# A change to a kernel

A Trainium2 kernel in raw Bass. Each change is traced through the code before it is run; then its result is given, and at the end why.

## The inputs

From the reference program:

~~~python
D_MODEL = 1024
BATCH = 1
SEQ = 256
DEPTH = 2
MIX_WIDTH = D_MODEL
POOL_WIDTH = MIX_WIDTH // 2
POOL_WINDOWS = (2, 4, 8, 16)
N_POOL_GROUPS = len(POOL_WINDOWS)
POOL_GROUP = POOL_WIDTH // N_POOL_GROUPS
ATTN_WIDTH = MIX_WIDTH - POOL_WIDTH
HEAD_DIM = 64
N_HEADS = ATTN_WIDTH // HEAD_DIM
N_KV_HEADS = 2
GQA_GROUP = N_HEADS // N_KV_HEADS
WINDOW = 128
BLOCK = 128
Q_OFF = POOL_WIDTH
K_OFF = Q_OFF + N_HEADS * HEAD_DIM
V_OFF = K_OFF + N_KV_HEADS * HEAD_DIM
IN_WIDTH = V_OFF + N_KV_HEADS * HEAD_DIM
N_KEYS = 128
N_EXPERTS = N_KEYS * N_KEYS
PEER_HEADS = 8
PEER_TOPK = 16
D_KEY = 256
D_HALF = D_KEY // 2
PEER_CHUNK = 128
RMS_EPS = 1e-6
N_MOD = 6
GRID_W = 64
ROPE_THETA = 10000.0
EPS = 1e-6
NEG_INF = -1e30
Q_BLOCK = 128
MLA_HEADS = 4
MLA_Q_RANK = 192
MLA_KV_RANK = 128
MLA_NOPE_DIM = 64
MLA_ROPE_DIM = 32
MLA_V_DIM = 64
DIFF_HEADS = 4
DIFF_QK_DIM = 32
DIFF_V_DIM = 64
SWA_Q_HEADS = 4
SWA_KV_HEADS = 2
SWA_GROUP = SWA_Q_HEADS // SWA_KV_HEADS
SWA_HEAD_DIM = 64
def setup_inputs(seed=0):
    out = dict(first_inputs(seed))
    for name, value in second_inputs(seed + 1).items():
        if name != "x":
            out[name + "_2"] = value
    return out
def setup_inputs(seed=0):
    import zlib
    import numpy as np
    out = dict(_drawn_inputs(seed))
    spreads = {}
    factors = {'norm2_g': 3.08,
     'q_norm_g': 5.02,
     'k_norm_g': 4.904,
     'mla_q_norm_g_2': 6.429,
     'diff_lambda_q1_2': 3.85,
     'diff_lambda_k1_2': 4.184,
     'diff_lambda_q2_2': 5.688,
     'diff_lambda_k2_2': 8.0,
     'diff_subln_g_2': 2.725,
     'swa_sinks_2': 8.0,
     'attn_sinks': 5.49,
     'out_g_mla_2': 2.982}
    for name, (base, spread) in spreads.items():
        noise = np.random.default_rng([zlib.crc32(name.encode()), seed]).standard_normal(out[name].shape)
        drawn = base * np.exp(spread * noise) if base else spread * noise
        out[name] = __import__('jax').numpy.asarray(drawn.astype(out[name].dtype))
    for name, factor in factors.items():
        out[name] = (out[name] * factor).astype(out[name].dtype)
    return out
~~~

## The kernel

This version passes the check below. Parts that the changes do not touch are left out, as marked.

~~~python
import math
from contextlib import ExitStack
import numpy as np
import concourse.bass as bass
from concourse import mybir
F32 = mybir.dt.float32
I32 = mybir.dt.int32
U32 = mybir.dt.uint32
ALU = mybir.AluOpType
ACT = mybir.ActivationFunctionType
AX = mybir.AxisListType.X
L = 2
SLOTS = 11
SLOT = 2048
AHEAD = 2
WIDE = 4
BATCH = 1
LIGHT = "light"
STEPS = 50
SPARE = 3
OWN = 1
SKEW = 2
PACE = 0
PAR = 3720
TINY = -3.0e38
EPS = 1e-6
C_ID, C_ND, C_ROPE, C_IOTA, C_END = 0, 128, 640, 1024, 1040
C_SM = C_ND
P1 = dict(n1=(0, 1024), n2=(1024, 1024), ps=(2048, 512), qg=(2560, 64), kg=(2624, 64), sink=(2688, 8), mg=(2696, 1024))
P2 = dict(n1=(0, 1024), n2=(1024, 1024), q=(2048, 192), kv=(2240, 128), lam=(2368, 128), sub=(2496, 64), sink=(2560, 4),
          oa=(2564, 256), oc=(2820, 256), od=(3076, 256))
X_CQ, X_CKV, X_KR, X_BQ, X_BV, X_SQ, X_SK, X_SV, X_NQ, X_NK, X_NV = 0, 192, 320, 352, 864, 1120, 1376, 1504, 1632, 1888, 2144
class Token:
    def __init__(self, sem, value=None):
        self.sem, self.value, self.used = sem, value, False
class Engine:
    def __init__(self, sem, chained=False):
        self.sem, self.items, self.chained, self.last = sem, [], chained, None
    def __call__(self, waits, fn):
        tok = Token(self.sem)
        self.items.append((flat([waits, self.last]), fn, tok, None))
        if self.chained:
            self.last = tok
        return tok
    def dma(self, waits, fn, sem, value):
        tok = Token(sem, value)
        self.items.append((flat(waits), fn, None, sem))
        return tok
    def number(self):
        n = 0
        for _, _, tok, _ in self.items:
            if tok is not None and tok.used:
                n += 1
                tok.value = n
    def emit(self, eng):
        seen = {}
        for waits, fn, tok, sem in self.items:
            for w in waits:
                if seen.get(id(w.sem), 0) < w.value:
                    seen[id(w.sem)] = w.value
                    eng.wait_ge(w.sem, w.value)
            ins = fn(eng)
            if sem is not None:
                ins.then_inc(sem, 16)
            elif tok is not None and tok.used:
                ins.then_inc(tok.sem, 1)
def flat(waits):
    out = []
    for w in waits:
        if isinstance(w, (list, tuple)):
            out += flat(w)
        elif w is not None:
            w.used = True
            out.append(w)
    return out
def bc(ap, shape):
    return ap.to_broadcast(shape)
def build(nc, I, out):
    with ExitStack() as ctx:
        def sb(name, n, dt=F32):
            return ctx.enter_context(nc.sbuf_tensor(name, [128, n], dt))
        def sem(name):
            return ctx.enter_context(nc.semaphore(name))
        X = sb("X", 2048)[:, :].rearrange("p (t d) -> p t d", t=2)
        MOD = sb("MOD", 5120)[:, :]
        G2 = sb("G2", 2048)[:, :]
        PARB = sb("PARB", PAR)[:, :]
        HT = sb("HT", 2048)[:, :].rearrange("p (c s) -> p c s", c=8)
        H = sb("H", 2048)[:, :].rearrange("p (t d) -> p t d", t=2)
        PRJ = sb("PRJ", 2560)[:, :]
        QK = sb("QK", 6144)[:, :]
        CST = sb("CST", C_END)[:, :]
        ONES = sb("ONES", 128)[:, :]
        ACC = sb("ACC", 1024)[:, :].rearrange("p (b n) -> p b n", b=2)
        DG = sb("DG", 4 * 128)[:, :].rearrange("p (b n) -> p b n", b=4)
        CREP = DG[:, 0:3, :]
        SC = sb("SC", 512)[:, :]
        GATE = sb("GATE", 256)[:, :]
        AV = sb("AV", 256)[:, :]
        EID = sb("EID", 256, I32)[:, :]
        TV = sb("TV", 2 * 64)[:, :]
        TI = sb("TI", 2 * 64, U32)[:, :]
        TC = sb("TC", 256)[:, :]
        RNG = sb("RNG", SLOTS * SLOT)[:, :]
        PS = ctx.enter_context(nc.psum_tensor("PS", [128, 8, 512], F32))
        pe, act, dve, pool, sp = (Engine(sem("s_" + n), n in ("act", "dve")) for n in ("pe", "act", "dve", "pool", "sp"))
        ld = [sem(f"ld{u}") for u in range(SLOTS)]
        ga = [sem(f"ga{u}") for u in range(SLOTS)]
        s_par, s_mod, s_x, s_out = sem("s_par"), sem("s_mod"), sem("s_x"), sem("s_out")
        s_md, s_row = sem("s_md"), sem("s_row")
        ident = CST[:, C_ID:C_ID + 128]
        JVS = [QK[:, 5120:6144]]
        slots = dict(free=[(u, []) for u in range(SLOTS)], n={})
        class Item:
            def __init__(self):
                self.u, self.waits = slots["free"].pop(0)
                self.ap = RNG[:, self.u * SLOT:(self.u + 1) * SLOT]
            def count(self, sem):
                slots["n"][id(sem)] = slots["n"].get(id(sem), 0) + 16
                return sem, slots["n"][id(sem)]
            def release(self, *toks):
                slots["free"].append((self.u, list(toks)))
        def load(src, n):
            it = Item()
            dst = it.ap[:, 0:n]
            it.tok = sp.dma(it.waits, lambda e: e.dma_start(dst, src), *it.count(ld[it.u]))
            it.ap = dst
            return it
        def stream(srcs):
            todo, under = list(srcs), []
            while todo or under:
                while todo and len(under) < 1 + AHEAD:
                    under.append(load(*todo.pop(0)))
                yield under.pop(0)
        bank = dict(free=[[] for _ in range(8)], next=0, pair=0, pairs=(2,))
        def single():
            b = 4 + bank["next"] % 4
            bank["next"] += 1
            return b, bank["free"][b]
        turn = dict(n=0, sc=0)
        def evac(dst, src, waits, scale=1.0):
            turn["n"] += 1
            if turn["n"] % 2:
                return act(waits, lambda e: e.activation(dst, src, ACT.Copy, scale=scale))
            if scale == 1.0:
                return dve(waits, lambda e: e.tensor_copy(dst, src))
            return dve(waits, lambda e: e.tensor_scalar(dst, src, scale, None, ALU.mult))
        def scratch(n):
            if turn["sc"] % 512 + n > 512:
                turn["sc"] += 512 - turn["sc"] % 512
            c = turn["sc"] % 512
            turn["sc"] += n
            return SC[:, c:c + n]
        def tt(dst, a, b, op, waits):
            return dve(waits, lambda e: e.tensor_tensor(dst, a, b, op))
        def stt(dst, a, s, b, op0, op1, waits):
            return dve(waits, lambda e: e.scalar_tensor_tensor(out=dst, in0=a, scalar=s, in1=b, op0=op0, op1=op1))
        def ts(dst, a, s1, s2, op0, op1, waits):
            if op1 is None:
                return dve(waits, lambda e: e.tensor_scalar(dst, a, s1, None, op0))
            return dve(waits, lambda e: e.tensor_scalar(dst, a, s1, s2, op0, op1))
        def mm(dst, a, b, start, stop_, waits=()):
            return pe(waits, lambda e: e.matmul(dst, a, b, start=start, stop=stop_))
        t_cst = sp.dma([], lambda e: e.dma_start(CST, I["cst"]), s_x, 16)
        COND = scratch(24)
        t_c = sp.dma([t_cst], lambda e: e.dma_start(COND[:, 0:8], I["cT"]), s_x, 32)
        t_x = sp.dma([t_c], lambda e: e.dma_start(X, I["x"].rearrange("(t p) d -> p t d", p=128)), s_x, 48)
        EPSC = sb("EPSC", 1)[:, :]
        SKB = sb("SKB", 256)[:, :]
        BB = ACC.rearrange("p b n -> p (b n)")
        s_bb = sem("s_bb")
        s_sm = sem("s_sm")
        s_row2 = [sem("s_row0"), sem("s_row1")]
        s_sk = sem("s_sk")
        t_one = dve([], lambda e: e.memset(ONES, 1.0))
        t_eps = dve([], lambda e: e.memset(EPSC, EPS))
        k1 = act([t_c], lambda e: e.activation(COND[:, 8:16], COND[:, 0:8], ACT.Exp, scale=-1.0))
        k1 = ts(COND[:, 8:16], COND[:, 8:16], 1.0, None, ALU.add, None, [k1])
        k1 = dve([k1], lambda e: e.reciprocal(COND[:, 8:16], COND[:, 8:16]))
        t_cond = tt(COND[:, 16:24], COND[:, 0:8], COND[:, 8:16], ALU.mult, [k1])
        t_rep = None
        for k in range(3):
            src = COND[:, 21 + k:22 + k]
            dst = CREP[:, k, :]
            t_rep = dve([t_cond], lambda e, dst=dst, src=src: e.tensor_copy(dst, bc(src, [128, 128])))
        st = dict(x=[[t_x], [t_x]], par=[], mod=[], ht=[], h=[[], []], prj=[], qa=[], qb=[], grp=[[], []], acc=[[], []],
                  npar=0, nmod=0, row=[[], []], gi=0, dg=[[] for _ in range(4)], dn=0, tv=[[], []], tn=0)
        def load_par(src, n):
            st["npar"] += 16
            t = sp.dma(st["par"], lambda e: e.dma_start(PARB[:, 0:n], src.partition_broadcast(128)), s_par, st["npar"])
            st["par"] = []
            return t
        def ada(l):
            if l == 0:
                tb = sp.dma([], lambda e: e.dma_start(MOD, I["bada"][0][0:5120].partition_broadcast(128)), s_mod, 16)
                tb2 = sp.dma([tb], lambda e: e.dma_start(G2[:, 0:1024], I["bada"][0][5120:6144].partition_broadcast(128)),
                             s_mod, 32)
            else:
                tb2 = None
            ws = stream([(I["wada"][l * 24 + b], 2048) for b in range(24)])
            done = []
            for b in range(24):
                w = next(ws)
                wv = w.ap.rearrange("p (k n) -> p k n", k=8)
                a = ACC[:, b % 2, 0:256]
                t = ts(a, wv[:, 0, :], COND[:, 16:17], None, ALU.mult, None, [w.tok, t_cond, st["acc"][b % 2]])
                for k in range(1, 5):
                    t = stt(a, wv[:, k, :], COND[:, 16 + k:17 + k], a, ALU.mult, ALU.add, [t])
                yield
                bk, fr = single()
                for k in range(3):
                    mm(PS[:, bk, 0:256], CREP[:, k, :], wv[:, 5 + k, :], k == 0, False, [w.tok, t_rep, fr])
                p = mm(PS[:, bk, 0:256], ONES, a, False, True, [t, t_one])
                w.release(p, t)
                st["acc"][b % 2] = [p]
                yield
                if l == 0:
                    m = MOD[:, b * 256:(b + 1) * 256] if b < 20 else G2[:, (b - 20) * 256:(b - 19) * 256]
                    t = tt(m, PS[:, bk, 0:256], m, ALU.add, [p, tb2])
                else:
                    m = ACC[0:1, b % 2, 256:512]
                    t = act([p, st["row"][b % 2]], lambda e, m=m, bk=bk: e.activation(m, PS[0:1, bk, 0:256], ACT.Copy))
                    dr = I["modd"][0:1, b * 256:(b + 1) * 256]
                    d = sp.dma([t], lambda e, m=m, dr=dr: e.dma_start(dr, m), s_row2[b % 2], 16 * (b // 2 + 1))
                    st["row"][b % 2] = [d]
                bank["free"][bk] = [t]
            st["ada"] = [t] if l == 0 else st["row"][0] + st["row"][1]
        def rstd(srcs, D, waits):
            n = len(srcs)
# ... lines 230 to 255 left out
        def norm(g, b, waits):
            s, ts_ = rstd([X[:, 0, :], X[:, 1, :]], 1024.0, [st["x"][0], st["x"][1]])
            hs = []
            for t in range(2):
                k = stt(H[:, t, :], X[:, t, :], s[:, t:t + 1], g, ALU.mult, ALU.mult, [ts_, waits, st["h"][t]])
                if b is not None:
                    k = tt(H[:, t, :], H[:, t, :], b, ALU.add, [k])
                hs.append(k)
            toks, last = transpose_tm(H, HT, hs, st["ht"])
            st["ht"] = []
            st["h"] = [[last], [last]]
            return toks, hs
        def tokens_by(hT, w, width, t, k8, waits, fr, bk):
            wv = w.ap.rearrange("p (k n) -> p k n", k=k8)
            for k in range(k8):
                p = mm(PS[:, bk, 0:width], hT[:, k, t * 128:(t + 1) * 128], wv[:, k, :], k == 0, k == k8 - 1,
                       [w.tok, waits, fr])
            return p
        def residual(items, hT, waits):
            for j, w in enumerate(items):
                for t in range(2):
                    bk, fr = single()
                    p = tokens_by(hT, w, 256, t, 8, waits, fr, bk)
                    xs = X[:, t, j * 256:(j + 1) * 256]
                    v = tt(xs, PS[:, bk, 0:256], xs, ALU.add, [p, st["x"][t]])
                    bank["free"][bk] = [v]
                    st["x"][t] = [v]
                w.release(p)
            st["ht"] = [p]
# ... lines 285 to 297 left out
        def group(t, maps, keys, scale, waits, Y, ycol, res, bias=None, sink=None, lam=None):
            n, it = len(maps), Item()
            nk = keys // 128
            P = it.ap[:, 0:1024].rearrange("p (i k) -> p i k", i=4)[:, 0:n, 0:keys]
            PT = it.ap[:, 1024:2048]
# ... lines 303 to 309 left out
            src, ready, pfree = sc, p, it.waits
            if bias is not None:
                ready = bias(P, sc, [p, pfree])
                src, pfree = P, []
# ... lines 314 to 316 left out
            k = dve([ready], lambda e: e.reduce_max(mx, src, AX))
            if sink is not None:
                k = tt(mx, mx, sink, ALU.max, [k])
            k = ts(ng, mx, -scale, None, ALU.mult, None, [k])
            for i in range(n):
                a = act([k, pfree], lambda e, i=i: e.activation(P[:, i, :], src[:, i, :], ACT.Exp, bias=ng[:, i:i + 1],
                                                                scale=scale, accum_out=rs[:, i:i + 1]))
            if bias is None:
                bank["free"][b0] = bank["free"][b0 + 1] = [a]
            if sink is not None:
                k = tt(mx, sink, mx, ALU.subtract, [k])
                e1 = act([k], lambda e: e.activation(mx, mx, ACT.Exp))
            yield
            ls = a
            if sink is not None:
                ls = tt(rs, rs, mx, ALU.add, [e1, a])
            r = dve([ls], lambda e: e.reciprocal(rd, rs))
            no, PO = n, P
            if lam is not None:
                no = n // 2
                k = r
# ... lines 338 to 364 left out
            o = PS[:, bk, 0:no * 64]
            if lam is not None:
                v = dve([p, st["yfree"]], lambda e: e.tensor_copy(Y[:, t, ycol:ycol + no * 64], o))
            else:
# ... lines 369 to 372 left out
            res.append((v, p))
        def overlapped(gens, wide=2):
            live, todo = [], list(gens)
            while live or todo:
                if todo and len(live) < wide:
                    live.append(todo.pop(0))
                for g in list(live):
                    if next(g, 0) == 0:
                        live.remove(g)
                yield
        def advance(gen):
            for _ in range(3):
                if next(gen, None) is not LIGHT:
                    return
        def after(ready, gen):
            while not ready():
                yield
            yield from gen
        def run(gen):
            for _ in gen:
                pass
# ... lines 394 to 396 left out
        JS = QK[:, 2048:3072]
        JD = QK[:, 3072:4096]
        HALF = QK[:, 4096:4608].rearrange("p (b i s) -> p b i s", b=2, i=2)
        S = QK[:, 4608:5120].rearrange("p (b i s) -> p b i s", b=2, i=2)
        st.update(kt=[[], []], qt=[], pl=[], half=[[], []], s=[[], []], pj=[[], []], hfree=[[], []], htf=[[], []])
        st.update(eid=[[], []])
        def norm1t(t, g, b, waits):
            s, tr = rstd([X[:, t, :]], 1024.0, [st["x"][t]])
            yield
            k = stt(H[:, t, :], X[:, t, :], s[:, 0:1], g, ALU.mult, ALU.mult, [tr, waits, st["hfree"][t]])
            hs = tt(H[:, t, :], H[:, t, :], b, ALU.add, [k])
            yield
            yield from transposed(t, hs)
        def transposed(t, hs):
# ... lines 411 to 424 left out
            st["hready"], st["htready"] = hs, out
        def mix(l, t, tk):
            c = lambda k: PARB[:, P1[k][0]:P1[k][0] + P1[k][1]]
            sh1, sc1, g1, sh2, sc2 = (MOD[:, i * 1024:(i + 1) * 1024] for i in range(5))
            if t == 0:
# ... lines 430 to 432 left out
                if l > 0:
                    t1 = sp.dma([st["ada"], st["modf"]], lambda e: e.dma_start(
                        MOD, I["modd"][0, 0:5120].partition_broadcast(128)), s_md, 16)
                    t2 = sp.dma([t1], lambda e: e.dma_start(
                        G2[:, 1024:2048], I["modd"][0, 5120:6144].partition_broadcast(128)), s_md, 32)
                    t3 = t2
                    for a0 in range(0, 6144, 1024):
# ... lines 440 to 444 left out
                        yield
                    st["ada"] = st["bf"]
                m1 = stt(sc1, sc1, 1.0, c("n1"), ALU.add, ALU.mult, [st["ada"], tp])
                m2 = stt(sc2, sc2, 1.0, c("n2"), ALU.add, ALU.mult, [st["ada"], tp])
                st["m"] = [m1, m2, tp]
                st["tp"] = tp
# ... lines 451 to 511 left out
                def bias(P, sc, waits, hg=hg, nd=nd):
                    for i in range(4):
                        k = stt(P[:, i, :], nd[:, 0:(t + 1) * 128], 2.0 ** -(hg * 4 + i + 1), sc[:, i, :],
                                ALU.mult, ALU.add, waits)
                    return k
# ... lines 517 to 595 left out
        def vmax(dst, src, waits):
            return dve(waits, lambda e: e.max(dst, src))
        def vindex(dst, top, src, waits):
            return dve(waits, lambda e: e.max_index(dst, top, src))
        def vreplace(dst, top, src, waits):
            return dve(waits, lambda e: e.match_replace(dst, top, src, TINY))
        def topk(t, h, S, ready, tk):
# ... lines 603 to 633 left out
            JF = JS[:, 256:288]
# ... lines 635 to 650 left out
            tk.append((c6, g))
        st.update(h2=[[], []], gate=[[], []], ada=[], modf=[], bf=[])
        def experts(l, t, tk, own, behind):
            owed, done = 0.0, 0
# ... lines 655 to 671 left out
            for b in range(128 // BATCH):
# ... lines 673 to 690 left out
                pend.append((its, j1 + b * BATCH))
                if len(pend) > SKEW:
                    k, p, lt = finish(*pend.pop(0))
                if len(tk) < 8:
                    for _ in range(OWN):
                        advance(own)
                if len(tk) == 8:
                    run(own)
                if len(tk) == 8 and behind is not None:
                    owed += max(0.0, (STEPS - done) / max(1, 128 // BATCH - SPARE - b))
                    while owed >= 1:
                        owed -= 1
# ... lines 703 to 707 left out
            for hf in range(2):
                xs = X[:, t, hf * 512:(hf + 1) * 512]
                k2 = tt(JD[:, 0:512], PS[:, hf, :], g2[:, hf * 512:(hf + 1) * 512], ALU.mult, [p, st["ada"]])
                v = tt(xs, JD[:, 0:512], xs, ALU.add, [k2, st["x"][t]])
                bank["free"][hf] = [v]
# ... lines 713 to 716 left out
        def rope(dst, src, n, half, tab, tmp, waits):
            cc = tab[:, 0:2 * half].rearrange("p (a b) -> p a b", a=2)
            ss = tab[:, 2 * half:4 * half].rearrange("p (a b) -> p a b", a=2)
            for z in range(2):
                c = bc(cc[:, z, :].unsqueeze(1), [128, n, half])
                k = tt(dst[:, :, z, :], src[:, :, z, :], c, ALU.mult, waits)
                s = bc(ss[:, z, :].unsqueeze(1), [128, n, half])
                k = tt(tmp[:, :, z, :], src[:, :, 1 - z, :], s, ALU.mult, waits)
            for z in range(2):
                k = tt(dst[:, :, z, :], dst[:, :, z, :], tmp[:, :, z, :], ALU.add, [k])
            return k
        def block2(l, tp):
# ... lines 729 to 743 left out
            Y = H
            st["yfree"] = [st["h"][0], st["h"][1]]
            A = QK[:, 0:2048].rearrange("p (i s) -> p i s", i=8)
            B = QK[:, 2048:6144].rearrange("p (i s) -> p i s", i=16)
# ... lines 748 to 751 left out
                lk = c("lam")[:, z * 64 + 32:z * 64 + 64]
                k = dve([tp, st.get("jva", [])], lambda e, lq=lq, lk=lk, z=z: e.tensor_tensor_reduce(
                    out=JVS[0][:, 0:32], in0=lq, in1=lk, scale=1.0, scalar=0.0, op0=ALU.mult, op1=ALU.add,
                    accum_out=ls[:, z:z + 1]))
            st["jv"] = [k]
            k = act([k], lambda e: e.activation(ls[:, 2:4], ls[:, 0:2], ACT.Exp))
            tlam = stt(ls[:, 4:5], ls[:, 2:3], lam0, ls[:, 3:4], ALU.add, ALU.subtract, [k])
            lam = ls[:, 4:5]
            wu = load(I["wuq"][l], 768)
            ct = Item()
            wk = load(I["wukv"][l], 512)
            KVB = PRJ[:, 0:1024].rearrange("p (t n) -> p t n", t=2)
            QF = PRJ[:, 1024:1792].rearrange("p (t n) -> p t n", t=2)
            TMP = PRJ[:, 1792:2560]
            tmpf = st["prj"]
            kv_t, qd = [], []
            lastqk = []
            for t in range(2):
                s, tr = rstd([prj[:, t, X_CQ:X_CQ + 192]], 192.0, [[pj[t]]])
                k1 = stt(prj[:, t, X_CQ:X_CQ + 192], prj[:, t, X_CQ:X_CQ + 192], s[:, 0:1], c("q"), ALU.mult, ALU.mult,
                         [tr, tp])
                s2, tr2 = rstd([prj[:, t, X_CKV:X_CKV + 128]], 128.0, [[pj[t]]])
                k2 = stt(prj[:, t, X_CKV:X_CKV + 128], prj[:, t, X_CKV:X_CKV + 128], s2[:, 0:1], c("kv"), ALU.mult,
                         ALU.mult, [tr2, tp])
                bk, fr = single()
                for (dd, a) in ((PS[:, bk, 0:128], prj[:, t, 0:128]), (PS[0:64, bk, 128:256], prj[:, t, 128:192]),
                                (PS[:, bk, 256:384], prj[:, t, X_CKV:X_CKV + 128])):
                    p = pe([k1, k2, fr, t_cst], lambda e, dd=dd, a=a: e.transpose(dd, a, ident))
                CT = ct.ap[:, t * 384:(t + 1) * 384]
                v1 = act([p, ct.waits], lambda e, CT=CT, bk=bk: e.activation(CT[:, 0:128], PS[:, bk, 0:128], ACT.Copy))
                v2 = act([v1], lambda e, CT=CT, bk=bk: e.activation(CT[0:64, 128:256], PS[0:64, bk, 128:256], ACT.Copy))
                v3 = act([v2], lambda e, CT=CT, bk=bk: e.activation(CT[:, 256:384], PS[:, bk, 256:384], ACT.Copy))
                bank["free"][bk] = [v1, v2, v3]
                wuv = wu.ap.rearrange("p (k n) -> p k n", k=2)
                bk, fr = single()
                mm(PS[:, bk, 0:384], CT[:, 0:128], wuv[:, 0, :], True, False, [v1, v2, v3, wu.tok, fr])
                pq = mm(PS[:, bk, 0:384], CT[0:64, 128:256], wuv[0:64, 1, :], False, True)
                kq = dve([pq, tmpf], lambda e, t=t, bk=bk: e.tensor_copy(QF[:, t, :], PS[:, bk, 0:384]))
                bank["free"][bk] = [kq]
                bk, fr = single()
                pk = mm(PS[:, bk, :], CT[:, 256:384], wk.ap, True, True, [wk.tok, fr])
                kk_ = act([pk, tmpf], lambda e, t=t, bk=bk: e.activation(KVB[:, t, :], PS[:, bk, :], ACT.Copy))
                bank["free"][bk] = [kk_]
                tab = rp(t)[:, 0:64]
                qv = QF[:, t, :].rearrange("p (i d) -> p i d", i=4)
                RQ = TMP[:, 0:128].rearrange("p (i d) -> p i d", i=4)
                kr_ = rope(RQ.rearrange("p i (a b) -> p i a b", a=2), qv[:, :, 64:96].rearrange("p i (a b) -> p i a b", a=2),
                           4, 16, tab, TMP[:, 128:256].rearrange("p (i a b) -> p i a b", i=4, a=2), [kq, t_cst, lastqk])
                kq2 = dve([kr_], lambda e, qv=qv, RQ=RQ: e.tensor_copy(qv[:, :, 64:96], RQ))
                RK = TMP[:, 256:288]
                kr2 = rope(RK.rearrange("p (i a b) -> p i a b", i=1, a=2),
                           prj[:, t, X_KR:X_KR + 32].rearrange("p (i a b) -> p i a b", i=1, a=2), 1, 16, tab,
                           TMP[:, 288:320].rearrange("p (i a b) -> p i a b", i=1, a=2), [pj[t], t_cst])
                KF = TMP[:, 320:704].rearrange("p (i d) -> p i d", i=4)
                kf1 = dve([kk_], lambda e, t=t, KF=KF: e.tensor_copy(
                    KF[:, :, 0:64], KVB[:, t, 0:256].rearrange("p (i d) -> p i d", i=4)))
                kf2 = dve([kr2], lambda e, KF=KF, RK=RK: e.tensor_copy(KF[:, :, 64:96], bc(RK.unsqueeze(1), [128, 4, 32])))
                a1, _ = heads_T(A[:, 0:4, :], [qv[:, i, :] for i in range(4)], 96, t, [kq2], st["qa"])
                a2, p2 = heads_T(A[:, 4:8, :], [KF[:, i, :] for i in range(4)], 96, t, [kf1, kf2], st["qa"])
                lastqk = [p2]
                qd += a1 + a2
                kv_t.append(kk_)
            wu.release(pq)
            wk.release(pk)
            ct.release(pk)
            latent, diff, window, near = [], [], [], []
            gm = []
            for t in range(2):
                maps = [(A[0:96, i, t * 128:(t + 1) * 128], A[0:96, 4 + i, :],
                         lambda kc, i=i: KVB[:, kc, 256 + i * 64:256 + (i + 1) * 64]) for i in range(4)]
                gm.append(group(t, maps, 256, 96.0 ** -0.5, [qd, kv_t], Y, 0, latent))
            RB = PRJ[:, 1024:1536]
            RT = PRJ[:, 1536:2048]
            prev = p2
            qdd = []
            for t in range(2):
                v = prj[:, t, X_BQ:X_BQ + 512].rearrange("p (i a b) -> p i a b", i=16, a=2)
                k = rope(RB.rearrange("p (i a b) -> p i a b", i=16, a=2), v, 16, 16, rp(t)[:, 0:64],
                         RT.rearrange("p (i a b) -> p i a b", i=16, a=2), [pj[t], prev])
                a, prev = heads_T(B, [RB[:, i * 32:(i + 1) * 32] for i in range(16)], 32, t, [k], [st["qb"], st["plf"]])
                qdd += a
            gd = []
            for t in range(2):
                for hg in range(2):
                    maps = [(B[0:32, hg * 4 + i, t * 128:(t + 1) * 128], B[0:32, 8 + hg * 4 + i, :],
                             lambda kc, i=i, hg=hg: prj[:, kc, X_BV + (hg * 2 + i // 2) * 64:X_BV + (hg * 2 + i // 2 + 1) * 64])
                            for i in range(4)]
                    gd.append(group(t, maps, 256, 32.0 ** -0.5, [qdd, tlam], Y, 256 + hg * 128, diff, lam=lam))
            qs, qn = [], []
            def window_heads():
                pv = prev
                for t in range(2):
                    v = prj[:, t, X_SQ:X_SQ + 384].rearrange("p (i a b) -> p i a b", i=6, a=2)
                    k = rope(RB[:, 0:384].rearrange("p (i a b) -> p i a b", i=6, a=2), v, 6, 32, rp(t)[:, 64:192],
                             RT[:, 0:384].rearrange("p (i a b) -> p i a b", i=6, a=2), [pj[t], pv])
                    yield
                    fr = [w for _, w in latent]
                    a, pv = heads_T(A[:, 0:4, :], [RB[:, i * 64:(i + 1) * 64] for i in range(4)], 64, t, [k], fr, 0.125)
                    b, pv = heads_T(A[:, 4:6, :], [RB[:, i * 64:(i + 1) * 64] for i in range(4, 6)], 64, t, [k], fr)
                    qs.extend(a + b)
                st["prj"] = [pv]
            gw = []
            for t in range(2):
                sm = CST[:, C_SM + t * 256:C_SM + (t + 1) * 256]
                def bias(P, sc, waits, sm=sm):
                    return tt(P, sc, bc(sm.unsqueeze(1), [128, 4, 256]), ALU.add, [waits, st["smw"]])
                maps = [(A[0:64, i, t * 128:(t + 1) * 128], A[0:64, 4 + i // 2, :],
                         lambda kc, i=i: prj[:, kc, X_SV + (i // 2) * 64:X_SV + (i // 2 + 1) * 64]) for i in range(4)]
                gw.append(group(t, maps, 256, 1.0, qs, Y, 512, window, bias=bias, sink=c("sink")))
            def near_heads():
                fr = [w for _, w in diff]
                for t in range(2):
                    a, _ = heads_T(B[:, 0:4, :], [prj[:, t, X_NQ + i * 64:X_NQ + (i + 1) * 64] for i in range(4)], 64, t,
                                   [pj[t]], fr, 0.125)
                    b, _ = heads_T(B[:, 4:8, :], [prj[:, t, X_NK + i * 64:X_NK + (i + 1) * 64] for i in range(4)], 64, t,
                                   [pj[t]], fr)
                    qn.extend(a + b)
                    yield
            gn = []
            for t in range(2):
                def bias(P, sc, waits, t=t):
                    nb = load(I["nab"][l * 2 + t], 1024)
                    k = tt(P, sc, nb.ap.rearrange("p (i k) -> p i k", i=4), ALU.add, [waits, nb.tok])
                    nb.release(k)
                    return k
                maps = [(B[0:64, i, t * 128:(t + 1) * 128], B[0:64, 4 + i, :],
                         lambda kc, i=i: prj[:, kc, X_NV + i * 64:X_NV + (i + 1) * 64]) for i in range(4)]
                gn.append(group(t, maps, 256, 1.0, qn, Y, 768, near, bias=bias))
            gw = [after(lambda: len(qs) >= 4, g) for g in gw]
            gn = [after(lambda: len(qn) >= 4, g) for g in gn]
            run(overlapped([*gm, gd[0], gd[1], gd[2], after(lambda: len(latent) == 2, window_heads()), gd[3], gw[0],
                            after(lambda: len(diff) == 4, near_heads()), gw[1], *gn], WIDE))
            last = [w for r in (latent, diff, window, near) for _, w in r]
            st["qa"], st["qb"], st["plf"], st["mod"] = last, last, [], last
            st["prj"] = st["prj"] + last
            ym = [[v for r in (latent, diff, window, near) for v, _ in r]] * 2
            hs = []
            s, tr = rstd([Y[:, t, o:o + 256] for t in range(2) for o in (0, 512, 768)], 256.0,
                         [ym[t] for t in range(2) for _ in range(3)])
            for t in range(2):
                for i, (o, g) in enumerate(((0, "oa"), (512, "oc"), (768, "od"))):
                    yy = Y[:, t, o:o + 256]
                    k = stt(yy, yy, s[:, t * 3 + i:t * 3 + i + 1], c(g), ALU.mult, ALU.mult, [tr, tp])
                yb = Y[:, t, 256:512].rearrange("p (i d) -> p i d", i=4)
                jb = JVS[0][:, 0:256].rearrange("p (i d) -> p i d", i=4)
                k2 = tt(jb, yb, yb, ALU.mult, [ym[t], st["jva"]])
                q = scratch(4)
                k2 = dve([k2], lambda e, q=q, jb=jb: e.reduce_sum(q, jb, AX))
                st["jv"] = [k2]
                k2 = act([k2], lambda e, q=q: e.activation(q, q, ACT.Sqrt, bias=EPSC, scale=1.0 / 64))
                k2 = dve([k2], lambda e, q=q: e.reciprocal(q, q))
                k2 = tt(yb, yb, bc(q.unsqueeze(2), [128, 4, 64]), ALU.mult, [k2])
                k2 = stt(yb, yb, 1.0 - lam0, bc(c("sub").unsqueeze(1), [128, 4, 64]), ALU.mult, ALU.mult, [k2])
                hs.append([k, k2])
            yt, last = transpose_tm(Y, HT, hs, st["ht"])
            st["h"] = [[last], [last]]
            residual([load(I["wout2"][l * 4 + j], 2048) for j in range(4)], HT, [yt])
            hts, _ = norm(c("n2"), None, [tp])
            st["par"] = hts
            AT = QK[:, 2048:3072].rearrange("p (b i s) -> p b i s", b=2, i=2)
            atf = [st["qb"], st["qb"]]
            last = None
            def down(b, at, wd):
                for t in range(2):
                    for hf in range(2):
                        for i in range(2):
                            p = mm(PS[:, t * 2 + hf, :], AT[:, b % 2, i, t * 128:(t + 1) * 128],
                                   wd.ap[:, i * 1024 + hf * 512:i * 1024 + (hf + 1) * 512], b == 0 and i == 0,
                                   b == 15 and i == 1, [at, wd.tok, bank["free"][t * 2 + hf]])
                wd.release(p)
                atf[b % 2] = [p]
                return p
            pend = None
            for b in range(16):
                w = load(I["wup"][l * 16 + b], 2048)
                wd = load(I["wdn"][l * 16 + b], 2048)
                wv = w.ap.rearrange("p (k n) -> p k n", k=8)
                bk, fr = single()
                for i in range(2):
                    for k in range(8):
                        p = mm(PS[:, bk, i * 256:(i + 1) * 256], wv[:, k, i * 128:(i + 1) * 128], HT[:, k, :],
                               k == 0, k == 7, [w.tok, hts, fr])
                pv = PS[:, bk, :].rearrange("p (i s) -> p i s", i=2)
                dst = AT[:, b % 2, :, :]
                r1 = act([p, atf[b % 2]], lambda e, dst=dst, pv=pv: e.activation(dst, pv, ACT.Relu))
                at = tt(dst, dst, dst, ALU.mult, [r1])
                bank["free"][bk] = [r1]
                w.release(p)
                st["ht"] = [p]
                if pend is not None:
                    down(*pend)
                pend = (b, at, wd)
            p = down(*pend)
            st["qb"] = [p]
            for t in range(2):
                for hf in range(2):
                    xs = X[:, t, hf * 512:(hf + 1) * 512]
                    v = tt(xs, PS[:, t * 2 + hf, :], xs, ALU.add, [p, st["x"][t]])
                    bank["free"][t * 2 + hf] = [v]
                st["x"][t] = [v]
        def counted(k, g):
            n = 0
            for r in g:
                n += r is None
                yield r
            print("STEPS", k, n)
        run(ada(0))
        heads = {(l, t): [] for l in range(L) for t in range(2)}
        order = [(l, t) for l in range(L) for t in range(2)]
        gens = {k: counted(k, mix(*k, heads[k])) for k in order}
        second = ada(1)
        own = gens[(0, 0)]
        for _ in range(200):
            if heads[(0, 0)]:
                break
            next(own)
            for _ in range(2):
                next(second, None)
        run(second)
        st["dg"] = [st["acc"][0] + st["acc"][1]] * 4
        for i, k in enumerate(order):
            behind = gens[order[i + 1]] if i + 1 < 4 else None
            experts(*k, heads[k], gens[k], behind)
            run(gens[k])
        st["qa"] = st["qt"] + st["kt"] + st["pl"]
        st["qb"] = st["x"][1] + st["half"][0] + st["half"][1]
        st["mod"] = st["x"][0] + st["x"][1]
        st["h"] = [st["x"][0] + st["htf"][0], st["x"][1]]
        st["ht"] = st["htf"][0] + st["htf"][1]
        st["par"] = st["x"][0] + st["x"][1]
        st["plf"] = []
        bank["pairs"] = (0, 2)
        t_sm = sp.dma([st["x"]], lambda e: e.dma_start(CST[:, C_SM:C_SM + 512], I["sm"]), s_sm, 16)
        JVS[0] = ACC.rearrange("p b n -> p (b n)")
        st["jv"], st["smw"] = [st["bf"], st["acc"]], [t_sm]
        for l in range(L):
            tp = load_par(I["par2"][l], 3332)
            block2(l, tp)
        tp = load_par(I["fing"], 1024)
        s, tr = rstd([X[:, 0, :], X[:, 1, :]], 1024.0, st["x"])
        for t in range(2):
            k = stt(X[:, t, :], X[:, t, :], s[:, t:t + 1], PARB[:, 0:1024], ALU.mult, ALU.mult, [tr, tp])
            st["x"][t] = [k]
        ov = out.rearrange("(t p) d -> p t d", p=128)
        t_o = sp.dma([st["x"]], lambda e: e.dma_start(ov, X), s_out, 16)
        sp([t_o], lambda e: e.nop())
        for e in (pe, act, dve, pool, sp):
            e.number()
        block = ctx.enter_context(nc.Block())
        @block.sync
        def _(e):
            sp.emit(e)
        @block.gpsimd
        def _(e):
            pool.emit(e)
        @block.scalar
        def _(e):
            act.emit(e)
        @block.vector
        def _(e):
            dve.emit(e)
        @block.tensor
        def _(e):
            pe.emit(e)
def constants():
    f = np.float32
    cst = np.zeros((128, C_END), f)
    cst[:, C_ID:C_ID + 128] = np.eye(128, dtype=f)
    pos = np.arange(256)
    q = pos.reshape(2, 128)
    d = q[:, :, None] - pos[None, None, :]
    nd = np.where((d >= 0) & (d < 128), -d.astype(f), f(-1e30))
    cst[:, C_ND:C_ND + 512] = nd.transpose(1, 0, 2).reshape(128, 512)
    sm = np.where(np.abs(d) <= 128, f(0), f(-1e30))
    tabs = []
    for dim in (32, 64):
        inv = (f(1.0) / (f(10000.0) ** (np.arange(0, dim, 2, dtype=f) / f(dim)))).astype(f)
        ang = (np.arange(256, dtype=f)[:, None] * inv[None, :]).astype(f)
        c, s = np.cos(ang).astype(f), np.sin(ang).astype(f)
        tabs += [c, c, -s, s]
    tab = np.concatenate(tabs, axis=1)
    cst[:, C_ROPE:C_ROPE + 384] = tab.reshape(2, 128, 192).transpose(1, 0, 2).reshape(128, 384)
    cst[:, C_IOTA:C_IOTA + 16] = np.arange(16, dtype=f)
    mg = np.zeros((4, 256, 256), f)
    for g, w in enumerate((2, 4, 8, 16)):
        dd = pos[None, :] - pos[:, None]
        mg[g] = np.where((dd >= 0) & (dd < w), f(1) / np.minimum(pos + 1, w).astype(f)[None, :], f(0))
        mg[g] -= np.eye(256, dtype=f)
    mg = mg.reshape(4, 2, 128, 2, 128).transpose(3, 2, 1, 0, 4)
    return cst, mg, sm.transpose(1, 0, 2).reshape(128, 512)
def layout(v):
    f = np.float32
    a = {k: np.asarray(x) for k, x in v.items()}
    def cols(w, n):
        l_, k, m = w.shape
        w = w.reshape(l_, k // 128, 128, m // n, n).transpose(0, 3, 2, 1, 4)
        return np.ascontiguousarray(w).reshape(l_ * (m // n), 128, (k // 128) * n)
    cst, mg, sm = constants()
    o = {"cst": cst, "sm": np.ascontiguousarray(sm.astype(f))}
    o["x"] = a["x"].reshape(256, 1024)
    o["mg0"], o["mg1"] = mg[0, :, 0:1].reshape(128, 512), mg[1].reshape(128, 1024)
    o["cT"] = np.ascontiguousarray(a["c"].reshape(8, 128).T)
    o["wada"] = cols(a["w_ada"], 256)
    o["bada"] = a["b_ada"]
    par = np.concatenate([a["norm1_g"], a["norm2_g"], a["pool_scale"], a["q_norm_g"], a["k_norm_g"], a["attn_sinks"],
                          a["mix_norm_g"]], axis=1)
    o["par1"] = par
    o["win1"] = cols(a["w_in"], 256)
    o["poolw"] = np.ascontiguousarray(a["pool_w"].transpose(0, 2, 1, 3)).reshape(L, 128, 512)
    o["wout1"] = cols(a["w_out"], 256)
    o["wq"] = cols(a["peer_wq"], 256)
    o["skT"] = np.ascontiguousarray(a["peer_subkeys"].transpose(0, 3, 1, 2)).reshape(L, 128, 256)
    for l in range(L):
        o[f"uv{l}"] = np.concatenate([a["peer_u"][l], a["peer_v"][l]], axis=1)
    o["par2"] = np.concatenate([a["norm1_g_2"], a["norm2_g_2"], a["mla_q_norm_g_2"], a["mla_kv_norm_g_2"],
                                a["diff_lambda_q1_2"], a["diff_lambda_k1_2"], a["diff_lambda_q2_2"], a["diff_lambda_k2_2"],
                                a["diff_subln_g_2"], a["swa_sinks_2"], a["out_g_mla_2"], a["out_g_swa_2"],
                                a["out_g_na_2"]], axis=1)
    o["fing"] = a["final_norm_g_2"]
    o["win2"] = cols(a["w_in_2"], 240)
    wuq = np.zeros((L, 256, 384), f)
    wuq[:, 0:192] = a["mla_w_uq_2"]
    o["wuq"] = np.ascontiguousarray(wuq.reshape(L, 2, 128, 384).transpose(0, 2, 1, 3)).reshape(L, 128, 768)
    o["wukv"] = np.concatenate([a["mla_w_uk_2"], a["mla_w_uv_2"]], axis=2)
    pos = np.arange(256)
    r, c = pos // 64, pos % 64
    start = np.clip(c - 8, 0, 48)
    inside = (c[None, :] >= start[:, None]) & (c[None, :] < start[:, None] + 16)
    ri = r[None, :] - r[:, None] + 7
    ci = np.clip(c[None, :] - c[:, None] + 15, 0, 30)
    nab = np.where(inside[None, None], a["na_rpb_2"][:, :, ri, ci], f(-1e30)).astype(f)
    o["nab"] = np.ascontiguousarray(nab.reshape(L, 4, 2, 128, 256).transpose(0, 2, 3, 1, 4)).reshape(L * 2, 128, 1024)
    o["wout2"] = cols(a["w_out_2"], 256)
    o["wup"] = cols(a["w_up_2"], 256)
    wd = a["w_down_2"].reshape(L, 16, 2, 128, 1024).transpose(0, 1, 3, 2, 4)
    o["wdn"] = np.ascontiguousarray(wd).reshape(L * 16, 128, 2048)
    return {k: np.ascontiguousarray(x) for k, x in o.items()}
def declare(nc, arrays):
    I = {k: nc.dram_tensor("in_" + k, a.shape, mybir.dt.from_np(a.dtype), kind="ExternalInput").ap()
         for k, a in arrays.items()}
    I["modd"] = nc.dram_tensor("modd", (1, 6144), F32).ap()
    out = nc.dram_tensor("out_x", (256, 1024), F32, kind="ExternalOutput").ap()
    build(nc, I, out)
def kernel(**inputs):
    import concourse.bacc as _bacc
    from concourse.bass_utils import run_bass_kernel_spmd as _run
    arrays = layout(inputs)
    nc = _bacc.Bacc("TRN2", target_bir_lowering=False, num_devices=1)
    declare(nc, arrays)
    r = _run(nc, [{"in_" + k: a for k, a in arrays.items()}], core_ids=[0])
    return r.results[0]["out_x"].reshape(1, 256, 1024)
~~~

## The check

Each version is built for the chip and then run in the instruction-level simulator with its race detector on. The run must end, and the outputs must be finite and agree with the reference within bounds. A version can fail by a data race, a semaphore race, a deadlock, NaN or inf, wrong values, a read of memory that it has not written, or a refusal by the build. The simulator fills memory that was never written with NaN and refuses most reads of bytes that still belong to an earlier tile.

## Change 1, to the kernel above

~~~diff
--- before.py
+++ after.py
@@ -16,10 +16,10 @@
 WIDE = 4
 BATCH = 1
 LIGHT = "light"
-STEPS = 50
-SPARE = 3
+STEPS = 44
+SPARE = 16
 OWN = 1
-SKEW = 2
+SKEW = 1
 PACE = 0
 PAR = 3720
 TINY = -3.0e38
@@ -949,16 +949,9 @@
                     v = tt(xs, PS[:, t * 2 + hf, :], xs, ALU.add, [p, st["x"][t]])
                     bank["free"][t * 2 + hf] = [v]
                 st["x"][t] = [v]
-        def counted(k, g):
-            n = 0
-            for r in g:
-                n += r is None
-                yield r
-            print("STEPS", k, n)
-        run(ada(0))
         heads = {(l, t): [] for l in range(L) for t in range(2)}
         order = [(l, t) for l in range(L) for t in range(2)]
-        gens = {k: counted(k, mix(*k, heads[k])) for k in order}
+        gens = {k: mix(*k, heads[k]) for k in order}
         second = ada(1)
         own = gens[(0, 0)]
         for _ in range(200):
~~~

### Trace

1. The diff, hunk by hunk.
 - `STEPS` goes from 50 to 44 and `SPARE` from 3 to 16. Both set how fast `experts` advances the generator `behind`.
 - `SKEW` goes from 2 to 1. It sets how many entries `pend` holds before `finish`, so it touches ring slots held.
 - `counted` is removed, and `gens` holds `mix(...)` directly.
 - `run(ada(0))` is removed, on the line between `counted` and `heads`. It touches `MOD`, `G2`, `ACC`, PSUM banks 4 to 7, ring slots, `s_mod` and `st["ada"]`.

2. Pacing constants. The line is `owed += max(0.0, (STEPS - done) / max(1, 128 // BATCH - SPARE - b))`.
 - With `BATCH = 1` the divisor at b=0 is 112, so the increment is 44/112 = 0.39. At b=60 the divisor is 52. At b=111 it is 1, and from b=112 to b=127 the `max(1, ...)` holds it at 1.
 - Can the divisor reach zero or go negative? The inner `max` closes that, and the outer one stops `owed` falling once `done` passes 44.
 - What if the generator still has steps left? `experts(*k, heads[k], gens[k], behind)` for the next k is handed it as `own`, and `if len(tk) == 8: run(own)` together with `run(gens[k])` exhausts it.
 - The body at lines 703 to 707 is left out.

3. `SKEW = 1`. The test is `if len(pend) > SKEW: k, p, lt = finish(*pend.pop(0))`.
 - At b=0 the list has length 1, so nothing is finished. At b=1 it has length 2, and the entry for b=0 is finished.
 - Formerly the first finish came at b=2. Fewer entries are held at once, so fewer of the 11 slots are held.
 - Could `p` be unset when `k2 = tt(JD[:, 0:512], PS[:, hf, :], ...)` reads it? It is set from b=1 onwards. The drain of the last entry sits in the left-out lines.
 - `finish` is left out, so its inner waits cannot be checked here. The printed lines show no fault in this hunk.

4. Removal of `counted`. It yielded every `r` of the inner generator, counted the `None` ones and printed. With `gens[k] = mix(...)` the yields are the same, including `LIGHT`, so `next(own)` and `advance` step as before. It issued no instruction and carried no token, so this hunk closes.

5. Removal of `run(ada(0))`: which instructions go with it?
 - `tb = sp.dma([], ... e.dma_start(MOD, I["bada"][0][0:5120].partition_broadcast(128)), s_mod, 16)`.
 - `tb2`, which writes `G2[:, 0:1024]` with `s_mod` value 32.
 - For each of 24 blocks: 5 partial products, a matmul group, and `t = tt(m, PS[:, bk, 0:256], m, ALU.add, [p, tb2])`. Blocks 0 to 19 fill `MOD` columns 0 to 5119, and blocks 20 to 23 fill `G2` columns 0 to 1023.
 - The assignment `st["ada"] = [t]`.

6. Does the remaining `second = ada(1)` write `MOD`?
 - With l=1 it takes `tb2 = None`, and the branch `if l == 0` chooses `m = MOD[...]` only for layer 0.
 - Its own branch sets `m = ACC[0:1, b % 2, 256:512]`, and the DMA goes to `I["modd"][0:1, b * 256:(b + 1) * 256]`. At b=0 that is modd 0 to 255, at b=12 it is 3072 to 3327, at b=23 it is 5888 to 6143.
 - `MOD` and `G2` get no byte from it. Its semaphores `s_row2` count 16 to 192 on each of two, as before, so nothing there waits on the removed call.

7. Does `mix` write `MOD` for layer 0? The load `t1 = sp.dma([st["ada"], st["modf"]], ... MOD, I["modd"][0, 0:5120]...)` stands under `if l > 0:`. For the key (0, 0), l is 0, so it is skipped. Lines 430 to 432 are left out, just before that branch, and are not guessed at. Of the printed lines, the layer 0 writers of `MOD` were the two in `ada` that no longer run.

8. Who reads `MOD` first?
 - The loop `for _ in range(200)` calls `next(own)`, with `own = gens[(0, 0)]`. That runs `m1 = stt(sc1, sc1, 1.0, c("n1"), ALU.add, ALU.mult, [st["ada"], tp])`.
 - `sc1` is `MOD[:, 1024:2048]` by `sh1, sc1, g1, sh2, sc2 = (MOD[:, i * 1024:(i + 1) * 1024] for i in range(5))`.
 - `st["ada"]` comes from `st.update(... ada=[], ...)`, so it is an empty list until some `ada` ends. The list `[st["ada"], tp]` reduces to `tp`, the parameter DMA.
 - Could `second` have finished by then and supplied a token? Even then that token covers writes of `modd`, and no bytes of `MOD`.
 - The read therefore meets columns that no earlier printed instruction wrote. `m2` reads `MOD[:, 4096:5120]` the same way.

9. Is the read perhaps harmless? The value is used as `(sc1 + 1) * n1` and overwrites `sc1`, and `norm1t` multiplies it into `H` as the gain. No memset of `MOD` is printed, and `t_one` covers only `ONES` and `t_eps` only `EPSC`. With the fill for unwritten memory, NaN would follow into `H`, the projections and `X`. The root event is the unwritten read.

10. Is it a race instead? No other instruction in the layer 0 stretch writes `MOD`. The layer 1 reload comes later and waits on `st["modf"]`, the freeing tokens. The first fault therefore has no competing writer; the bytes simply have none.

11. The remaining places, briefly. The constants `t_cond`, `t_rep` and `t_one` are built outside `ada`, so `ada(1)` still has its inputs: `CREP` and `ONES` are written before its matmuls by their waits. `st["acc"]` starts as two empty lists, which is right for a first use of `ACC`. `g2` in `experts` reads the other removed target for layer 0: `G2[:, 0:1024]` also has no printed writer, and the list given to `k2` is `[p, st["ada"]]`.

12. Weighing. The pacing and skew hunks close, apart from the unseen body of `finish`. The removal of `run(ada(0))` is not a matter of order: on every schedule `m1` reads `MOD[:, 1024:2048]` before anything writes it. The forecast is a failure by a read of memory that was never written. The nearest alternative is the same fault reported as NaN spreading from that read.

Verdict before the run: it reads memory that it has not written, or goes out of bounds (chance of passing: 3 in 100).

### Result

The version read memory that it had not written, or went out of bounds.

~~~text
RuntimeError: Attempt to read data for sbuf tensor MOD (id: 7) accessed memory that's uninitialized
~~~

## Trying a fix

Step 8 found it: the message's tensor MOD is the one that m1 reads as sc1, MOD[:, 1024:2048], while for layer 0 only ada(0) wrote it. A repair has to issue ada(0) again before the first next(own); that also writes G2[:, 0:1024] and sets st["ada"].

~~~diff
--- before.py
+++ after.py
@@ -950,4 +950,5 @@
                     bank["free"][t * 2 + hf] = [v]
                 st["x"][t] = [v]
+        run(ada(0))
         heads = {(l, t): [] for l in range(L) for t in range(2)}
         order = [(l, t) for l in range(L) for t in range(2)]
~~~

The 24 blocks of ada(0) again fill MOD and G2 columns 0 to 1023 and leave a token in st["ada"] before m1 is issued, as in the passing version. What stays open is the rest of the change: STEPS 44, SPARE 16 and SKEW 1 reorder instructions around the left-out finish, and a second fault there would have been hidden. Fewer slots are held, so a pass is likely. Chance of passing: 90 in 100.

The patched version passed the check.

The run confirms that with `run(ada(0))` back before the first `next(own)` the check passes, together with `STEPS = 44`, `SPARE = 16`, `SKEW = 1` and no `counted`; none of these was run alone, and the patched version was not run on a chip. The patch cures the fault, because the values are computed again. It gives up only the removal of that call. The waits that come back with it, such as that of `m1` on the token in `st["ada"]` and those of `ada(1)` on the halves of `ACC` and the PSUM banks that `ada(0)` used, are those of the first kernel.

## Why change 1 failed

The deciding rule is that memory must be written before it is read; the check states it. Before the change, `run(ada(0))` protected these lines: it issued the writers and left its last token in `st["ada"]`, on which `m1` waits. A chip would be harmed as well (not run): by the code, layer 0 would scale with whatever bytes SBUF held.

The trace in hindsight. The forecast was right. Step 8 decided it, after steps 6 and 7 had shown that neither `ada(1)` nor the reload in `mix` supplies layer 0. The message names the tensor but no instruction, so `m1` is the likely reader.

Steps 7 and 10 go too far in saying that nothing else printed writes `MOD` in layer 0: `m1` and `m2` write it in place, over `sc1` and `sc2`. The same holds for the words "only ada(0) wrote it" in the try, which are right for the time before `m1` reads. Each reads its columns before writing them, so the unwritten read and the absence of a race still stand. Step 9's statement that `norm1t` takes this gain rests on a call that is left out, and its NaN spread was not reached: the read itself was refused. Step 11's `G2` point rests on the left-out definition of `g2`; the restored call writes `G2[:, 0:1024]` in the patched version.

The result settles the doubt between an unwritten read and NaN. The patched version also keeps `SKEW = 1`, `STEPS = 44` and `SPARE = 16`, so those settings pass this check together with the restored call.

To carry over. When a cleanup deletes a helper, check the neighbouring lines for a call that goes with it, and for each buffer that call filled find another writer that runs before the first read, on the first layer as well as later ones.
